# A change to a kernel

A Trainium2 kernel in raw Bass. Each change is traced through the code before it is run; then its result is given, and at the end why.

## The inputs

From the reference program:

~~~python
D_MODEL = 1024
BATCH = 1
SEQ = 256
DEPTH = 1
HG_HEADS = 4
HG_KEY_DIM = 128
HG_VAL_DIM = 128
HG_CHUNK = 64
HG_QK_W = HG_HEADS * HG_KEY_DIM
HG_V_W = HG_HEADS * HG_VAL_DIM
ATT_Q_HEADS = 8
ATT_KV_HEADS = 2
ATT_HEAD_DIM = 64
ATT_GROUP = ATT_Q_HEADS // ATT_KV_HEADS
ATT_Q_W = ATT_Q_HEADS * ATT_HEAD_DIM
ATT_KV_W = ATT_KV_HEADS * ATT_HEAD_DIM
WINDOW = 128
ATT_BLOCK = 128
ROPE_THETA = 500000.0
ROPE_DIM = ATT_HEAD_DIM // 4
N_EXPERTS = 32
TOP_K = 4
D_EXPERT = D_MODEL
SWIGLU_ALPHA = 1.702
SWIGLU_LIMIT = 7.0
MOE_BLOCK = 128
EPS = 1e-6
IN_WIDTHS = (HG_QK_W, HG_QK_W, HG_V_W, HG_V_W, ATT_Q_W, ATT_KV_W, ATT_KV_W, D_MODEL, D_MODEL)
IN_WIDTH = HG_QK_W * 2 + HG_V_W * 2 + ATT_Q_W + ATT_KV_W * 2 + D_MODEL * 2
SB_HEADS = 8
SB_HEAD_DIM = 64
SB_WIDTH = SB_HEADS * SB_HEAD_DIM
Q_BLOCK = 128
CONV_GROUPS = 8
CONV_GROUP_DIM = 64
CONV_WIDTH = CONV_GROUPS * CONV_GROUP_DIM
CONV_KSIZE = 3
N_BRANCHES = 2
N_GROUPS = 4
EXPERTS_PER_GROUP = 8
TOP_K_IN_GROUP = 2
def setup_inputs(seed=0):
    out = dict(first_inputs(seed))
    for name, value in second_inputs(seed + 1).items():
        if name != "x":
            out[name + "_2"] = value
    return out
def setup_inputs(seed=0):
    import zlib
    import numpy as np
    out = dict(_drawn_inputs(seed))
    spreads = {}
    factors = {'norm1_gain': 3.552,
     'lower_bound_logits': 4.565,
     'hg_norm_gain': 3.014,
     'q_norm_gain': 8.0,
     'k_norm_gain': 8.0,
     'attn_sinks': 30.616,
     'b_router': 17.082,
     'b_up': 31.144,
     'b_down': 37.063,
     'q_norm_g_2': 4.111,
     'k_norm_g_2': 3.646,
     'b_router_group_2': 16.838,
     'b_router_expert_2': 17.361,
     'norm2_gain': 4.813,
     'norm_ffn_g_2': 2.684}
    for name, (base, spread) in spreads.items():
        noise = np.random.default_rng([zlib.crc32(name.encode()), seed]).standard_normal(out[name].shape)
        drawn = base * np.exp(spread * noise) if base else spread * noise
        out[name] = __import__('jax').numpy.asarray(drawn.astype(out[name].dtype))
    for name, factor in factors.items():
        out[name] = (out[name] * factor).astype(out[name].dtype)
    return out
~~~

## The kernel

This version passes the check below. Parts that the changes do not touch are left out, as marked.

~~~python
import numpy as np
import concourse.bass as bass
from concourse import mybir
from contextlib import ExitStack
F32 = mybir.dt.float32
F32R = mybir.dt.float32r
I32 = mybir.dt.int32
U32 = mybir.dt.uint32
ALU = mybir.AluOpType
ACT = mybir.ActivationFunctionType
AX = mybir.AxisListType.X
P = 128
SEQ, D = 256, 1024
TT, KD = SEQ // P, D // P
# ... lines 15 to 19 left out
NE, CAP, CAP2 = 32, 64, 32
# ... lines 21 to 33 left out
_const("ident", _p == _f)
# ... lines 35 to 47 left out
for _n, _w in [("w_r1", KD * NE), ("w_r2", KD * 36), ("hg_gain", 128), ("q_gain", 64), ("k_gain", 64), ("sink", 8),
               ("b_r1", NE), ("b_r2", 36), ("q_gain2", 64), ("k_gain2", 64), ("cols", 36), ("shiftT", 8), ("scaleT", 8), ("cond", 8), ("lb", 4),
               ("one_lb", 4), ("lbd", 4), ("posf", 2), ("ss", 4), ("rs", 2), ("ang", 16), ("rn", 16), ("rr", 16), ("cos", 16),
               ("sin", 16), ("decay", 16), ("ssh", 8), ("rsh", 8), ("ssa", 32), ("rsa", 32), ("m", 16), ("nm", 16),
               ("es", 16), ("den", 16), ("cond32", KD * 32)]:
# ... lines 53 to 81 left out
def program(nc, t, out):
    ctx = ExitStack()
    with ctx:
# ... lines 85 to 87 left out
        def S(name):
            if name not in sems:
                sems[name] = ctx.enter_context(nc.semaphore(name))
            return sems[name]
# ... lines 92 to 98 left out
        hT, hT_r = sb_twice("hT", [P, KD, SEQ])
# ... lines 100 to 109 left out
        PS = ctx.enter_context(nc.psum_tensor("PS", [P, 8, 512], F32))
# ... lines 111 to 113 left out
        def sm(name, n=None):
            a, w = SMALL[name]
            return small[:, a:a + (n or w)]
# ... lines 117 to 120 left out
        ident = C("ident")
# ... lines 122 to 149 left out
        def in_block(n, blk2):
            cols_ = IN_COLS2 if blk2 else IN_COLS
            lo, cn = D * sum(c for _, c in cols_[:n]), cols_[n][1]
            return t["w_in_2" if blk2 else "w_in"][lo:lo + D * cn].rearrange("(p k n) -> p k n", p=P, k=KD)
        def unit_load(eng, u, desc, done=None):
# ... lines 155 to 161 left out
            elif kind == "in":
                src = in_block(desc[1], blk2)
                dst = slots[s][:, 0:KD * src.shape[2]].rearrange("p (k n) -> p k n", k=KD)
# ... lines 165 to 168 left out
            else:
                dst = slots[s].rearrange("p (k n) -> p k n", k=KD)
# ... lines 171 to 218 left out
        for r_ in range(len(ROUNDS)):
# ... lines 220 to 224 left out
            elif kind_of(r_) == WHOLE:
                PIECES.append((r_, True) + tuple(a[:, 0:2048].rearrange("p (k n) -> p k n", k=KD) for a in both))
            else:
                for i_ in range(2):
                    if kind_of(r_) == BY_COLS:
                        PIECES.append((r_, i_ == 1) + tuple(a.rearrange("p (k n) -> p k n", k=KD)
# ... lines 231 to 262 left out
        hT_low = ring2_r[:, 1, 2048:4096].rearrange("p (k t) -> p k t", k=KD)
# ... lines 264 to 283 left out
        hT_flat = hT[:, :, :].rearrange("p k t -> p (k t)")
# ... lines 285 to 363 left out
        M, LG, EX = rt_part(TT, NE), rt_part(TT, 36), rt_part(TT, 36)
# ... lines 365 to 371 left out
        shift_parts = rt[:, 512:768].rearrange("p (k n) -> p k n", k=KD)
# ... lines 373 to 391 left out
        def rms_end(act, n, squares, first_half, second_half):
# ... lines 393 to 399 left out
            def root(tile):
                act.wait_ge(S("mean_square"), RMS_SEEN[n] + 1 + tile)
                nc.scalar.sqrt(sm("rs")[:, tile:tile + 1], sm("ss")[:, tile:tile + 1]).then_inc(S("rms"), 1)
# ... lines 403 to 419 left out
            nc.scalar.activation(xgt.rearrange("p (i k q) -> p i k q", i=2, k=2),
                                 PS[:, 0, :].rearrange("p (i q k) -> p i k q", i=2, k=2), ACT.Copy).then_inc(S(f"{X}_xgt"), 1)
            act.wait_ge(S(f"{X}_xgT_done"), g + 1)
            nc.scalar.activation(xg1, PS[:, 0, :], ACT.Copy).then_inc(S(f"{X}_xg"), 1)
        def moe1_act(act, X, it, last):
            act.wait_ge(S(f"{X}_glu"), it + 1)
            nc.scalar.activation(sg, glu, ACT.Sigmoid, scale=1.702).then_inc(S(f"{X}_sg"), 1)
            if not last:
                moe1_act_gather(act, X, it + 1)
        def moe2_act_gather(act, X, g):
            for b in range(2):
                act.wait_ge(S(f"{X}_gath_done"), 2 * g + b + 1)
                nc.scalar.activation(xg2[:, 512 * b:512 * (b + 1)], PS[:, b, :], ACT.Copy).then_inc(S(f"{X}_xg"), 1)
        def moe2_act(act, X, it, last):
            act.wait_ge(S(f"{X}_gu_done"), 2 * it + 1)
            nc.scalar.activation(sg2, PS[:, 2, 0:256], ACT.Sigmoid).then_inc(S(f"{X}_sg"), 1)
            if not last:
                moe2_act_gather(act, X, it + 1)
            for b in range(2):
                act.wait_ge(S(f"{X}_down_done"), 2 * it + b + 1)
                nc.scalar.activation(ye2[:, 512 * b:512 * (b + 1)], PS[:, b, :], ACT.Copy).then_inc(S(f"{X}_ye"), 1)
        def mm(o, w, m, first, last):
            return nc.tensor.matmul(o, w, m, start=first, stop=last)
        def keep_warm_short(n, bank):
            for _ in range(n):
                mm(PS[:, bank, 0:P], ident, ident, True, True)
        def keep_warm(n, bank):
            for _ in range(n):
                mm(PS[:, bank, :], ident, consts[:, 0:512], True, True)
        def transpose_h(pe, n):
            for i in range(TT):
                pe.wait_ge(S("h"), H_SEEN[n] + i + 1)
                for k in range(KD):
                    c = (k % 4) * P
                    last = nc.tensor.transpose(PS[:, 4 + 2 * i + k // 4 if n != "n1" else 2 * (k // 4) + i, c:c + P], h[:, i, k * P:(k + 1) * P], ident)
                last.then_inc(S("h_transposed"), 1)
        def transpose_first(pe, n):
            pe.wait_ge(S("h"), H_SEEN[n] + 1)
            src = h if n == "n2" else z4
            for i in range(TT):
                for k in range(4):
                    last = nc.tensor.transpose(PS[:, i, k * P:(k + 1) * P], src[:, i, k * P:(k + 1) * P], ident)
            last.then_inc(S("h_transposed"), 1)
        def transpose_second(pe, i, n):
            pe.wait_ge(S("h"), H_SEEN[n] + 2 + i)
            src = h if n == "n2" else z4
# ... lines 466 to 481 stand in the diff
            mm(at_[:, 0:32], C("before"), M[:, 0, :], True, True)
            mm(at_[:, 64:96], C("ones"), M[:, 0, :], True, False)
            mm(at_[:, 64:96], C("before"), M[:, 1, :], False, True).then_inc(S("positions"), 1)
            mm(counts, C("ones"), M[:, 0, :], True, False)
            mm(counts, C("ones"), M[:, 1, :], False, True).then_inc(S("positions"), 1)
        def moe1_gather(pe, X, g, sel):
            pe.wait_ge(S(f"{X}_sel"), sel)
            for i in range(TT):
                for dh in range(2):
                    last = mm(PS[64 * dh:64 * dh + 64, 0, :], selS[:, i * CAP:(i + 1) * CAP],
                              h[:, i, 512 * dh:512 * (dh + 1)], i == 0, i == TT - 1)
            last.then_inc(S(f"{X}_gath_done"), 1)
        def moe1_gather_T(pe, X, g):
            pe.wait_ge(S(f"{X}_xgt"), g + 1)
            for c in range(4):
                last = nc.tensor.transpose(PS[:, 0, c * P:(c + 1) * P], xgt[:, c * P:(c + 1) * P], ident)
            last.then_inc(S(f"{X}_xgT_done"), 1)
        def moe1_bias(pe, X, sel):
            pe.wait_ge(S(f"{X}_sel"), sel)
            for b in range(2):
                mm(PS[:, 2 + b, :], selB, bup[:, 512 * b:512 * (b + 1)], True, False)
        def moe1_scatter(pe, X, it, by_tile=False, bias_rows=False):
            pe.wait_ge(S(f"{X}_ye"), it + 1)
            pe.wait_ge(S(f"{X}_added"), it + 1)
            for i in range(TT):
                for dh in range(2):
                    q = slice(64 * dh, 64 * dh + 64)
                    last = mm(PS[:, 4 + 2 * i + dh, :], swT[q, i * P:(i + 1) * P], ye[q, 0:512], True, not bias_rows)
                    if bias_rows:
                        last = mm(PS[:, 4 + 2 * i + dh, :], GT[:, i * P:(i + 1) * P], bdown[:, dh * 512:(dh + 1) * 512], False, True)
                if by_tile:
                    last.then_inc(S(f"{X}_scat_tile"), 1)
            if not by_tile:
                last.then_inc(S(f"{X}_scat_done"), 1)
        def moe1_pe(pe, X, it, sel, arrived, first, last, early=None, by_parts=None, bias_rows=False):
            pe.wait_ge(S(f"{X}_xgt" if by_parts else f"{X}_xg"), it + 1)
            for i in range(4):
                if by_parts and i == 1:
                    by_parts()
                    pe.wait_ge(S(f"{X}_xg"), it + 1)
                arrived(pe, i)
                w = moe1_dst(i)
                for kk in range(2):
                    c = 128 * (2 * (i % 2) + kk) + 64 * (i // 2)
                    for b in range(2):
                        for half in range(2):
                            n = half * 1024 + b * 512
                            mm_ = mm(PS[64 * half:64 * half + 64, 2 + b, :], xg1[:, c:c + CAP],
# ... lines 530 to 539 left out
            for i in range(4):
                mm_ = nc.tensor.transpose(PS[:, 1, i * P:(i + 1) * P], actb[:, i * P:(i + 1) * P], ident)
            mm_.then_inc(S(f"{X}_at_done"), 1)
            for i in range(TT):
                mm_ = nc.tensor.transpose(PS[:, 2, i * P:(i + 1) * P], selW[:, i * P:(i + 1) * P], ident)
# ... lines 545 to 548 left out
            for i in range(2):
                arrived(pe, 4 + i)
                w = moe1_dst(4 + i)
                for kk in range(4):
                    for dh in range(2):
                        c = kk * P + i * CAP
                        w_ = early_weights(early, kk, dh * 512) if i and early is not None else w[:, kk, dh * 512:(dh + 1) * 512]
                        mm_ = mm(PS[64 * dh:64 * dh + 64, 1, :], aT[:, c:c + CAP], w_, i == 0 and kk == 0, i == 1 and kk == 3)
# ... lines 557 to 563 left out
        def moe2_gather(pe, X, g):
            pe.wait_ge(S(f"{X}_sel"), 2 * g + 1)
            for k in range(KD):
                for i in range(TT):
                    last = mm(PS[:, k // 4, (k % 4) * P:(k % 4 + 1) * P], h[:, i, k * P:(k + 1) * P],
# ... lines 569 to 571 left out
        def moe2_scatter(pe, X, it, b, onto):
            pe.wait_ge(S(f"{X}_ye"), 2 * it + b + 1)
            for i in range(TT):
                last = mm(PS[:, 4 + 2 * b + i, :], swT2[:, i * P:(i + 1) * P], ye2[:, b * 512:(b + 1) * 512], not onto, not onto)
            last.then_inc(S(f"{X}_scat_done"), 1)
        def moe2_scatter_tile(pe, X, it, b, i):
            pe.wait_ge(S(f"{X}_ye"), 2 * it + b + 1)
            mm(PS[:, 4 + 2 * b + i, :], swT2[:, i * P:(i + 1) * P], ye2[:, b * 512:(b + 1) * 512], False, True)\
                .then_inc(S(f"{X}_scat_done" if i else f"{X}_scat_tile"), 1)
        def moe2_pe(pe, X, it, where, arrived, last, by_columns=False):
            pe.wait_ge(S(f"{X}_sel"), 2 * it + 2)
            pe.wait_ge(S(f"{X}_xg"), 2 * it + 1)
            for i in range(TT):
                mm_ = nc.tensor.transpose(PS[:, 0, i * P:(i + 1) * P], selW2[:, i * P:(i + 1) * P], ident)
            mm_.then_inc(S(f"{X}_swt_done"), 1)
            for i in range(2):
# ... lines 588 to 591 left out
                for k in range(KD):
                    if i == 0 and k == 4:
                        pe.wait_ge(S(f"{X}_xg"), 2 * it + 2)
                    for j in range(4):
                        q = slice(CAP2 * j, CAP2 * (j + 1))
                        mm_ = nc.tensor.matmul(PS[q, 2 + i, 0:256], xg2[:, k * P + CAP2 * j:k * P + CAP2 * (j + 1)],
                                               moe2_weights(where, 2 * i + j // 2, j % 2, k),
                                               start=k == 0, stop=k == KD - 1, tile_position=(0, CAP2 * j))
# ... lines 600 to 604 left out
            for i in range(2):
                mm_ = nc.tensor.transpose(PS[:, 2, i * P:(i + 1) * P], act2[:, i * P:(i + 1) * P], ident)
# ... lines 607 to 670 left out
        def moe1_dve(v, X, it, e, p, iota, first, last, first_pass=False):
# ... lines 672 to 721 left out
        def moe2_dve(v, X, it, quad, iota, last, onto=False):
# ... lines 723 to 745 left out
        def _(sp):
# ... lines 747 to 867 left out
            sp.wait_ge(S("x_in_sums"), 1)
# ... lines 869 to 896 left out
        def _(pool):
# ... lines 898 to 916 left out
            wr1 = sm("w_r1").rearrange("p (k n) -> p k n", k=KD)
            wr2 = sm("w_r2").rearrange("p (k n) -> p k n", k=KD)
            for ks in (slice(0, 4), slice(4, 8)):
                small_load(wr1[:, ks, :], t["w_router"][0].rearrange("(k p) n -> p k n", p=P)[:, ks, :], "ffn_params")
                small_load(wr2[:, ks, 0:4], t["w_router_group_2"][0].rearrange("(k p) n -> p k n", p=P)[:, ks, :], "ffn_params")
                small_load(wr2[:, ks, 4:36], t["w_router_expert_2"][0].rearrange("(k p) n -> p k n", p=P)[:, ks, :], "ffn_params")
# ... lines 923 to 955 left out
        def _(act):
# ... lines 957 to 971 left out
            for i in range(TT):
                A(hT[:, 4 * i:4 * i + 4, :], x[:, i, :].rearrange("p (k n) -> p k n", k=4), ACT.Square,
                  accum_out=sm("ss")[:, i:i + 1]).then_inc(S("squares"), 1)
            act.wait_ge(S("mean_square"), 1)
            nc.scalar.sqrt(sm("rs"), sm("ss")[:, 0:2]).then_inc(S("rms"), 1)
# ... lines 977 to 1084 left out
            def first_half():
                A(hT[:, 0:4, :].rearrange("p k (i n) -> p i k n", i=TT), PS[:, 0:2, :].rearrange("p i (k n) -> p i k n", n=P),
                  ACT.Copy).then_inc(S("hT_A"), 1)
            def second_half(n, i):
                act.wait_ge(S("h_transposed"), T_SEEN[n] + 2 + i)
                A(hT[:, 4:8, i * P:(i + 1) * P], PS[:, 2 + i, :].rearrange("p (k n) -> p k n", n=P), ACT.Copy)\
# ... lines 1091 to 1114 left out
            for i in range(TT):
                act.wait_ge(*((S("m1_added"), NE + 1) if i else (S("x_ready"), 4)))
                A(hT[:, 4 * i:4 * i + 4, :], x[:, i, :].rearrange("p (k n) -> p k n", k=4), ACT.Square,
                  accum_out=sm("ss")[:, i:i + 1]).then_inc(S("squares"), 1)
                act.wait_ge(S("mean_square"), 4 + i)
                nc.scalar.sqrt(sm("rs")[:, i:i + 1], sm("ss")[:, i:i + 1]).then_inc(S("rms"), 1)
# ... lines 1121 to 1171 left out
            rms_end(act, "n4", at(A2MAP, "h").rearrange("p (k t) -> p k t", k=KD), first_half, second_half)
            act.wait_ge(S("rms"), RMS_SEEN["n4"] + 3)
            A(at(A2MAP, "h", 1024, 1024).rearrange("p (k q) -> p q k", k=KD), z4[:, 1, :].rearrange("p (q k) -> p q k", k=KD),
              ACT.Copy, scale=sm("rs")[:, 1:2]).then_inc(S("hT_A"), 1)
# ... lines 1176 to 1198 left out
        def _(pe):
# ... lines 1200 to 1219 left out
            def split_tokens(r, lo=(hT_low[:, 0:4, :], hT_low[:, 4:8, :]), ready=None, after_first=None):
                o = PS[:, banks(r), :]
                def product(j, parts, first, last):
                    nk, n = parts[0][1].shape[1:3]
                    for i in range(TT):
                        for k in range(nk):
                            for m, (a, w) in enumerate(parts):
                                ins = mm(o[:, i, 0:n], a[:, k, i * P:(i + 1) * P], w[:, k, :],
# ... lines 1228 to 1236 left out
            def first_tokens():
                o = PS[:, banks(0), :]
                for n in range(2):
                    pe.wait_ge(S("hT_A" if n else "h_banks_A"), 1)
                    ks = slice(4 * n, 4 * n + 4)
                    w_up, w_low = upper(n), PIECES[n][3]
                    for m, (a, w, name, count) in enumerate(((hT_up[:, ks, :], w_up, "w_upper", n + 1),
                                                             (hT_up[:, ks, :], w_low, "w_lower" if n else "first_lower", 1),
                                                             (hT_low[:, ks, :], w_up, "hT_lower", 1))):
                        pe.wait_ge(S(name), count)
                        for i in range(TT):
                            for k in range(4):
                                last = mm(o[:, i, :], a[:, k, i * P:(i + 1) * P], w[:, k, :],
                                          n == 0 and m == 0 and k == 0, n == 1 and m == 2 and k == 3)
                    last.then_inc(S("big_done") if n else S("half_done"), 1)
            def split_cols(r, up=hT_up, lo=hT_low, between=None):
                o = PS[:, banks(r), :].rearrange("p b (c t) -> p (b c) t", c=2)
                def product(j, parts, first, last):
                    nk, nc_ = parts[0][1].shape[1], parts[0][1].shape[2] // P
                    for c in range(nc_):
                        for k in range(nk):
                            for m, (a, w) in enumerate(parts):
                                ins = mm(o[:, nc_ * j + c, :], w[:, k, c * P:(c + 1) * P], a[:, k, :],
# ... lines 1260 to 1262 left out
            def ada(n):
# ... lines 1264 to 1267 left out
                for kk in range(2):
                    k = 2 * kp + kk
                    for j in range(4):
                        last = nc.tensor.matmul(PS[32 * j:32 * j + 32, 7, :],
                                                sm("cond32")[:, 32 * k:32 * k + 32], w[:, kk, 512 * j:512 * (j + 1)],
                                                start=k == 0, stop=k == KD - 1, tile_position=(0, 32 * j))
# ... lines 1274 to 1276 left out
            nc.tensor.transpose(PS[:, 4, 0:36], rows[0:36, :], ident[0:36, 0:36]).then_inc(S("rowsT"), 1)
# ... lines 1278 to 1281 left out
            nc.tensor.transpose(PS[:, 5, 0:2], rows[64:66, :], ident[64:66, 64:66]).then_inc(S("rowsT"), 1)
# ... lines 1283 to 1286 left out
            for c in range(4):
                last = nc.tensor.transpose(PS[:, 4, c * P:(c + 1) * P], modrow[:, 0, c * P:(c + 1) * P], ident)
            last.then_inc(S("rowsT"), 1)
            keep_warm_short(6, 7)
# ... lines 1291 to 1294 left out
            keep_warm_short(6, 4)
# ... lines 1296 to 1303 left out
            for r in range(3):
                o = aux_bank()
                for j in range(2):
                    for i in range(TT):
                        last = nc.tensor.transpose(o[:, (2 * j + i) * P:(2 * j + i + 1) * P], qk[:, i, 2 * r + j, :], ident)
# ... lines 1309 to 1312 left out
            def att_score(o, hh, qtile, keys):
                q = slice(64 * (hh % 2), 64 * (hh % 2) + 64)
                return mm(o, qkT[q, hh // 2, qtile * P:(qtile + 1) * P], qkT[q, 4 + hh // 4, 0:keys], True, True)
# ... lines 1316 to 1336 left out
            for b in range(3):
                for r in range(2):
                    o = aux_bank()
                    for j in range(4):
                        last = nc.tensor.transpose(o[:, j * P:(j + 1) * P], s[:, 4 * r + j, b * P:(b + 1) * P], ident)
# ... lines 1342 to 1348 left out
            for r in range(2):
                o = aux_bank().rearrange("p (m t) -> p m t", m=2)
                for j in range(4):
                    hh = 4 * r + j
                    q, kv = slice(64 * (hh % 2), 64 * (hh % 2) + 64), slice(HD * (hh // 4), HD * (hh // 4) + HD)
                    mm(o[q, j // 2, :], vv[:, 0, kv], pT0[:, hh, :], True, False)
                    last = mm(o[q, j // 2, P:256], vv[:, 1, kv], pT1[:, hh, :], False, True)
# ... lines 1356 to 1359 left out
            for g in range(8):
                for i in range(4):
                    n = SUB * (i + 1)
                    for par in range(2):
                        hc, q0 = 2 * g + par, 64 * par
                        last = mm(o[q0:q0 + n, g, SUB * i:SUB * i + SUB], kt_view(i)[:, hc, :],
# ... lines 1366 to 1372 left out
            for i in range(TT):
                o = aux_bank()
                for hh in range(HH):
                    last = nc.tensor.transpose(o[:, hh * P:(hh + 1) * P], kd[:, hh, i * P:(i + 1) * P], ident)
                last.then_inc(S("aux_done"), 1)
            for c in range(3):
                i, q = c // 2, slice(64 * (c % 2), 64 * (c % 2) + 64)
                o = aux_bank()
                pe.wait_ge(S("hg_kdT"), i + 1)
                for hh in range(HH):
                    last = mm(o[:, hh * P:(hh + 1) * P], kdT[q, i, hh, :], vals[q, i, hh, :], True, True)
                last.then_inc(S("aux_done"), 1)
            split_cols(8)
            st = at(A1MAP, "st").rearrange("p (h t i) -> p h t i", h=HH, t=TT)
            qb = at(A1MAP, "q").rearrange("p (h t) -> p h t", h=HH)
            states = at(A1MAP, "state").rearrange("p (c h v) -> p c h v", c=3, h=HH)
            pe.wait_ge(S("hg_st"), 1)
            for i in range(TT):
                o = aux_bank()
                pe.wait_ge(S("hg_state"), 2 * i + 1)
                halves = [(2 * i + par, slice(64 * par, 64 * par + 64)) for par in range(2)]
                for hh in range(HH):
                    for c, q in halves:
                        last = mm(o[q, hh * P:(hh + 1) * P], st[q, hh, i, :], vals[q, i, hh, :], True, c == 0)
                    for c, q in halves:
                        if c:
                            last = mm(o[q, hh * P:(hh + 1) * P], qb[:, hh, c * CH:(c + 1) * CH], states[:, c - 1, hh, :],
                                      False, True)
                last.then_inc(S("aux_done"), 1)
            split_cols(9)
            o = aux_bank()
            for c in range(4):
                last = nc.tensor.transpose(o[:, c * P:(c + 1) * P], modrow[:, 1, c * P:(c + 1) * P], ident)
            last.then_inc(S("aux_done"), 1)
            pe.wait_ge(S("hg_out"), 1)
            ho = at(A1MAP, "o").rearrange("p (t h v) -> p t h v", t=TT, h=HH)
            for r in range(2):
                o = aux_bank()
                for j in range(2):
                    for i in range(TT):
                        last = nc.tensor.transpose(o[:, (2 * j + i) * P:(2 * j + i + 1) * P], ho[:, i, 2 * r + j, :], ident)
                last.then_inc(S("aux_done"), 1)
            pe.wait_ge(S("att_oT"), 2)
            split_cols(10, att_up, att_low)
            split_cols(11, att_up, att_low)
            pe.wait_ge(S("hg_oT"), 2)
            split_cols(12, oT_up, oT_low)
            split_cols(13, oT_up, oT_low)
            split_tokens(14, merged1_low, "merged_lower")
            split_tokens(15, merged1_low, None, lambda: transpose_first(pe, "n2"))
            w_r1 = sm("w_r1").rearrange("p (k n) -> p k n", k=KD)
            pe.wait_ge(S("shift_products"), 1)
            mm(PS[:, 6, 480:512], C("ones"), shift_sums, True, True).then_inc(S("logits"), 1)
# ... lines 1426 to 1436 stand in the diff
            keep_warm_short(5, 7)
            pe.wait_ge(S("m1_sel"), 1)
            for part in range(2):
                for i in (part, part + 2):
                    for k in range(2):
                        c = P * k + CAP * (i // 2)
                        for tile in range(TT):
                            last = mm(PS[:, part, c:c + CAP], h[:, tile, 256 * i + k:256 * i + 256:2],
                                      selS[:, tile * CAP:(tile + 1) * CAP], tile == 0, tile == TT - 1)
                        if i == 0 and k == 0:
                            last.then_inc(S("m1_xgT_done"), 1)
                last.then_inc(S("m1_gath_done" if part else "m1_gath_part"), 1)
            pe.wait_ge(S("b_up_split"), 1)
            moe1_bias(pe, "m1", 2)
            def gates_T():
                pe.wait_ge(S("weights"), 1)
                for i in range(TT):
                    last = nc.tensor.transpose(PS[0:NE, 6, i * P:(i + 1) * P], G[:, i, 0:NE], ident)
                last.then_inc(S("gT"), 1)
            def arrival(e, register=None):
                def arrived(pe, i):
                    if MOE1 + 6 * e + i in EARLY_UNITS:
                        pe.wait_ge(S("early"), 16 * EARLY_LOADS)
                    else:
                        if i == 5 and register is None and e in (0, EARLY[0]):
                            pe.wait_ge(S("early"), 16 * EARLY_LOADS)
                        sl, n = loaded(MOE1 + 6 * e + i)
                        pe.wait_ge(sl, n if register is None else 16 * register + (n - 16 * e))
                return arrived
            moe1_pe(pe, "m1", 0, 1, arrival(0), True, False, by_parts=gates_T)
            pe.wait_ge(S("m1_flag"), 1)
            more = pe.value_load(flag[0:1, 0:1], min_val=0, max_val=SEQ)
            def experts_up_to(e0, e1):
                with pe.Fori(e0 + 1, e1) as e:
                    moe1_pe(pe, "m1", e, e + 1, arrival(e0 + 1, e), False, False)
                moe1_pe(pe, "m1", e1, e1 + 1, arrival(e1), False, False, early=EARLY.index(e1), bias_rows=e1 == EARLY[0])
            for e0, e1 in zip((0,) + EARLY[0:3], EARLY[0:4]):
                experts_up_to(e0, e1)
            def last_experts():
                experts_up_to(EARLY[3], EARLY[4])
                with pe.Fori(EARLY[-1] + 1, NE - 1) as e:
                    moe1_pe(pe, "m1", e, e + 1, arrival(EARLY[-1] + 1, e), False, False)
                moe1_pe(pe, "m1", NE - 1, NE, arrival(NE - 1), False, True)
            with pe.If(more > CAP):
                last_experts()
                with pe.Fori(0, EXTRA) as p:
                    def again(e):
# ... lines 1484 to 1500 left out
            def mid_tokens():
                wait(pe, round_free(r - 2))
                o = PS[:, banks(r), :]
                for j in range(2):
                    ks = slice(4 * j, 4 * j + 4)
                    wu, wl = upper(M0 + j), PIECES[M0 + j][3]
                    xu, xl = hT_up[:, ks, :], hT_low[:, ks, :]
                    pe.wait_ge(S("w_upper"), M0 + j + 1)
                    for m, (i, a, w) in enumerate(((0, xu, wu), (0, xl, wu), (1, xu, wu), (0, xu, wl), (1, xu, wl), (1, xl, wu))):
# ... lines 1510 to 1515 left out
                        for k in range(4):
                            last = mm(o[:, i, :], a[:, k, i * P:(i + 1) * P], w[:, k, :],
# ... lines 1518 to 1527 left out
            for n in range(4):
                o = aux_bank()
                for j in range(2):
                    for i in range(TT):
                        last = nc.tensor.transpose(o[:, (2 * j + i) * P:(2 * j + i + 1) * P], qk2[:, i, 2 * n + j, :], ident)
# ... lines 1533 to 1535 left out
            def sb_score(m):
                o = [aux_bank() for _ in range(2)]
                for par in range(2):
                    q = slice(64 * par, 64 * par + 64)
                    mm(o[par][:, 0:256], qkT2[q, 4 + m, 0:P], qkT2[q, m, :], True, True)
                for par in range(2):
                    q = slice(64 * par, 64 * par + 64)
                    mm(o[par][:, 256:384], qkT2[q, 4 + m, P:256], qkT2[q, m, P:256], True, True).then_inc(S("aux_done"), 1)
            sb_score(0)
            split_cols(r + 6, between=lambda: sb_score(1))
            sb_score(2)
            split_cols(r + 7, between=lambda: sb_score(3))
            split_cols(r + 8)
            sp_up = at(A2MAP, "sp_up", mem=arena_r).rearrange("p (h n) -> p h n", h=8)
            sp_low = at(A2MAP, "sp", mem=arena_r).rearrange("p (h n) -> p h n", h=8)
            from_here, ones = (at(A2MAP, "sums", P * n, P, mem=arena_r) for n in range(2))
            def sb_suffixes(g):
                pe.wait_ge(S("sb_sp"), 3 + g)
                for hh in (4 * g, 4 * g + 2):
                    o = aux_bank().rearrange("p (h n) -> p h n", h=2)
                    for part in (sp_up, sp_low):
                        mm(o, from_here, part[:, hh:hh + 2, 0:256], part is sp_up, False)
                    for part in (sp_up, sp_low):
                        last = mm(o[:, :, P:256], ones, part[:, hh:hh + 2, 256:384], False, part is sp_low)
                    last.then_inc(S("aux_done"), 1)
                o = aux_bank().rearrange("p (h n) -> p h n", h=4)
                for part in (sp_up, sp_low):
                    last = mm(o, from_here, part[:, 4 * g:4 * g + 4, 256:384], part is sp_up, part is sp_low)
                last.then_inc(S("aux_done"), 1)
            sb_suffixes(0)
            split_cols(r + 9, between=lambda: sb_suffixes(1))
            pe.wait_ge(S("conv"), 1)
            split_cols(r + 10, cv_up, cv_low)
            za = at(A2MAP, "z").rearrange("p (h n) -> p h n", h=8)
            v2 = at(A2MAP, "v").rearrange("p (t d) -> p t d", t=TT)
            for n in range(2):
                pe.wait_ge(S("sb_a"), n + 1)
                o = aux_bank().rearrange("p (m t) -> p m t", m=2)
                for j in range(4):
                    hh = 4 * n + j
                    q = slice(64 * (hh % 2), 64 * (hh % 2) + 64)
                    mm(o[q, j // 2, :], v2[:, 0, hh * HD:(hh + 1) * HD], za[:, hh, 0:256], True, False)
                    last = mm(o[q, j // 2, P:256], v2[:, 1, hh * HD:(hh + 1) * HD], za[:, hh, 256:384], False, True)
                last.then_inc(S("aux_done"), 1)
            split_cols(r + 11, cv_up, cv_low)
            pe.wait_ge(S("att_oT"), 4)
            for n in range(2):
                split_cols(r + 12 + n, sb_up, hT_low[:, 0:4, :])
            for n in range(2):
                split_tokens(r + 14 + n, (merged2_low, hT_low[:, 4:8, :]), "merged_lower" if n == 0 else None,
                             lambda: transpose_first(pe, "n4"))
            w_r2 = sm("w_r2").rearrange("p (k n) -> p k n", k=KD)
# ... lines 1588 to 1604 stand in the diff
            more = pe.value_load(flag[0:1, 1:2], min_val=0, max_val=SEQ)
            def arrival2(q):
                def arrived(pe, i):
                    wait(pe, quad_loaded(q, i))
                    if (q, i) == (1, 5):
                        pe.wait_ge(S("early"), 16 * EARLY_LOADS + 16)
                return arrived
            for q in range(NQ - 1):
                moe2_pe(pe, "m2", q, q, arrival2(q), False)
            moe2_pe(pe, "m2", NQ - 1, NQ - 1, arrival2(NQ - 1), True, True)
            with pe.If(more > CAP2):
                with pe.Fori(0, EXTRA2) as p:
                    def again2(q):
                        def arrived(pe, i):
                            if i == 0:
                                pe.wait_ge(S("x2_loaded"), 96 * (NQ * p + q) + 96)
                        return arrived
                    moe2_gather(pe, "m2", NQ * (p + 1))
                    with pe.Fori(0, NQ - 1) as q:
                        moe2_pe(pe, "m2", NQ * (p + 1) + q, OVERFLOW, again2(q), False)
                    moe2_pe(pe, "m2", NQ * (p + 1) + NQ - 1, OVERFLOW, again2(NQ - 1), True)
        @block.vector
        def _(v):
            count, aux = {}, [0]
            def sig(ins, name):
                count[name] = count.get(name, 0) + 1
                ins.then_inc(S(name), 1)
                v.wait_ge(S(name), count[name])
            def L(ins):
                sig(ins, "v_step")
            def aux_bank():
                while AUX_EVAC[aux[0]] != "V":
                    aux[0] += 1
                r = aux[0]
                aux[0] += 1
                v.wait_ge(S("aux_done"), r + 1)
                return PS[:, 4 + r % 3, :]
            def begin(r):
                v.wait_ge(S("big_done"), r + 1)
                return PS[:, banks(r), :]
            TS, TV, STT, CP = V.tensor_scalar, V.tensor_tensor, V.scalar_tensor_tensor, V.tensor_copy
            sig(V.memset(modrow[:, :, :], 0.0), "modrow_zero")
            v.wait_ge(S("rowsT"), 1)
            cols = sm("cols")
            L(CP(cols, PS[:, 4, 0:36]))
            sig(TV(sm("lbd"), cols[:, 8:12], cols[:, 12:16], ALU.subtract), "cols")
            sig(CP(sm("one_lb"), sm("lbd")), "cols")
            v.wait_ge(S("sig_c"), 1)
            L(TV(sm("cond"), sm("cond"), cols[:, 0:8], ALU.mult))
            sig(CP(sm("cond32").rearrange("p (k m) -> p k m", k=KD), bc_last(sm("cond"), 32)), "cond32")
# ... lines 1655 to 1661 left out
            L(V.reciprocal(sm("rs"), sm("rs")))
            for i in range(TT):
                sig(TS(h[:, i, :], x[:, i, :], sm("rs")[:, i:i + 1], None, ALU.mult), "h")
# ... lines 1665 to 1675 left out
            for dst, turn, add in ((rr, 0.0, 0.0), (rn, 0.25, float(np.float32(np.pi / 2)))):
# ... lines 1677 to 1680 left out
                L(STT(out=dst, in0=t_, scalar=-C1, in1=ang, op0=ALU.mult, op1=ALU.add))
                L(STT(out=dst, in0=t_, scalar=-C2, in1=dst, op0=ALU.mult, op1=ALU.add))
                L(STT(out=dst, in0=t_, scalar=-C3, in1=dst, op0=ALU.mult, op1=ALU.add))
# ... lines 1684 to 1690 left out
            for j in range(2):
                CP(sm("shiftT")[:, 4 * j:4 * j + 4], mT[:, 32 * j, :])
                last = STT(out=sm("scaleT")[:, 4 * j:4 * j + 4], in0=mT[:, 64 + 32 * j, :], scalar=1.0,
# ... lines 1694 to 1696 left out
            h_full = at(A1MAP, "s", 0, 2048).rearrange("p (k t) -> p k t", k=KD)
# ... lines 1698 to 1789 left out
            for r in range(2):
                o = aux_bank().rearrange("p (h n) -> p h n", h=4)
                sig(STT(out=s[:, r:8:2, 0:P], in0=o, scalar=HD ** -0.5, in1=bc_mid(wb[:, P:256], 4),
                        op0=ALU.mult, op1=ALU.add), "aux_free_V")
            for r in range(4):
                o = aux_bank().rearrange("p (h n) -> p h n", h=2)
                h0 = 4 * (r // 2) + r % 2
                sig(STT(out=s[:, h0:h0 + 3:2, P:384], in0=o, scalar=HD ** -0.5, in1=bc_mid(wb, 2),
# ... lines 1798 to 1856 left out
            for c in range(3):
# ... lines 1858 to 1860 left out
                else:
                    for hh in range(HH):
                        last = STT(out=states[:, c, hh, :], in0=states[:, c - 1, hh, :], scalar=decay[:, 4 * hh + c:4 * hh + c + 1],
# ... lines 1864 to 1881 left out
            for g in range(8):
                c = slice(128 * g, 128 * (g + 1))
                last = STT(out=ho[:, c], in0=ho[:, c], scalar=sm("rsh")[:, g:g + 1], in1=gs[:, c], op0=ALU.mult, op1=ALU.mult)
# ... lines 1885 to 1909 left out
            L(V.reduce_sum(expert, ident.rearrange("p (a e) -> p e a", a=4), axis=AX))
# ... lines 1911 to 1926 left out
            v.wait_ge(S("bdown"), 16)
            sig(TV(bdown, bdown, G2[0:NE, :], ALU.mult), "bdown_scaled")
            v.wait_ge(S("ffn_params"), 16 * 7)
            v.wait_ge(S("row_in"), 64)
            L(STT(out=A2, in0=A2, scalar=1.0, in1=gain, op0=ALU.add, op1=ALU.mult))
            sig(V.memset(sm("ang"), 0.0), "gain_free")
            split_lower(v, 26)
            L(V.memset(rt, 0.0))
            L(V.memset(SL, 512.0))
            xt = at(A1MAP, "gates", 2048, 1024)
            c = slice(0, 512)
            o = begin(14)
            sig(TV(xt.rearrange("p (t n) -> p t n", t=TT), o, bc_mid(G1[:, c], TT), ALU.mult), "big_free_V")
            sig(TV(x[:, :, c], x[:, :, c], xt.rearrange("p (t n) -> p t n", t=TT), ALU.add), "x_ready")
            sig(TV(h[:, :, c], x[:, :, c], bc_mid(A2[:, c], TT), ALU.mult), "h")
            L(TV(shift_parts, sm("w_r1").rearrange("p (k n) -> p k n", k=KD), bc_last(sm("shiftT"), NE), ALU.mult))
            sig(V.reduce_sum(shift_sums, shift_parts.rearrange("p k n -> p n k"), axis=AX), "shift_products")
            def mean(name, tile):
                ss = sm("ss")
                v.wait_ge(S("squares"), (5 if name == "n2" else 11) + tile)
                L(TV(ss[:, tile:tile + 1], ss[:, tile:tile + 1], ss[:, 2 + tile:3 + tile], ALU.add))
                sig(TS(ss[:, tile:tile + 1], ss[:, tile:tile + 1], 1.0 / D, EPS, ALU.mult, ALU.add), "mean_square")
            def inverse_root(name, tile):
                v.wait_ge(S("rms"), RMS_SEEN[name] + 1 + tile)
                L(V.reciprocal(sm("rs")[:, tile:tile + 1], sm("rs")[:, tile:tile + 1]))
            c = slice(512, 1024)
            for i in range(TT):
                xt_i = xt[:, 512 * i:512 * (i + 1)]
                wait(v, first_tile_done(15) if i == 0 else (S("big_done"), 16))
                last = TV(xt_i, PS[:, banks(15).start + i, :], G1[:, c], ALU.mult)
                if i == 0:
                    L(last)
                else:
                    sig(last, "big_free_V")
                sig(TV(x[:, i, c], x[:, i, c], xt_i, ALU.add), "x_ready")
                sig(TV(h[:, i, c], x[:, i, c], A2[:, c], ALU.mult), "h")
                if i == 0:
                    mean("n2", 0)
            def normed(i):
                v.wait_ge(S("h_transposed"), T_SEEN["n2"] + 2 + i)
                return STT(out=h[:, i, :], in0=h[:, i, :], scalar=sm("rs")[:, i:i + 1], in1=SH2, op0=ALU.mult, op1=ALU.add)
            inverse_root("n2", 0)
            L(normed(0))
            mean("n2", 1)
            inverse_root("n2", 1)
            v.wait_ge(S("logits"), 1)
            L(TV(sm("b_r1"), sm("b_r1"), PS[:, 6, 480:512], ALU.add))
# ... lines 1974 to 1980 stand in the diff
            def largest(values, n):
                for i in range(TT):
                    last = V.max(V8[:, i, :], values[:, i, :])
                L(last)
                L(V.memset(V8[:, :, n:8], TAKEN))
                for i in range(TT):
                    last = V.match_replace(LEFT[:, i, :], V8[:, i, :], values[:, i, :], TAKEN)
                L(last)
                sig(TS(M[:, :, :], LEFT[:, :, :], TAKEN, None, ALU.is_equal), "mask")
            def weights_of_chosen():
                L(TV(G[:, :, 0:NE], EX[:, :, 4:36], M[:, :, :], ALU.mult))
                L(V.reduce_sum(ESUM, G[:, :, 0:NE], axis=AX))
            def weights_done():
                L(V.reciprocal(ESUM, ESUM))
                sig(TV(G[:, :, 0:NE], G[:, :, 0:NE], bc_last(ESUM, NE), ALU.mult), "weights")
            largest(LG[:, :, 0:NE], 4)
            sig(TV(EX[:, :, 4:36], LG[:, :, 0:NE], bc_last(V8[:, :, 0], NE), ALU.subtract), "router_arg")
            def slot_numbers(n):
                v.wait_ge(S("positions"), 2 * n - 1)
                L(STT(out=SL[:, :, 0:NE], in0=position_banks(n)[0][:, 0:64 * TT].rearrange("p (t e) -> p t e", t=TT)[:, :, 0:NE],
                      scalar=-512.0, in1=M[:, :, :], op0=ALU.add, op1=ALU.mult))
                L(TS(SL[:, :, 0:NE], SL[:, :, 0:NE], 512.0, None, ALU.add))
            def largest_count(f, m):
                v.wait_ge(S("positions"), 2 * f + 2)
                L(V.reduce_max(CMAX[:, 0:1], position_banks(f + 1)[1], axis=AX))
                sig(CP(flag[:, f:f + 1], CMAX[:, 0:1]), f"{m}_flag")
            L(normed(1))
            slot_numbers(1)
            iota0 = C("iota")[:, 0:CAP]
            moe1_select_tokens(0, iota0).then_inc(S("m1_sel"), 1)
            moe1_select_bias(0).then_inc(S("m1_sel"), 1)
            v.wait_ge(S("router_exp"), 1)
            weights_of_chosen()
            weights_done()
            moe1_select_weights(0, iota0)
            largest_count(0, "m1")
            more = v.value_load(flag[0:1, 0:1], min_val=0, max_val=SEQ)
            sig(V.memset(sm("ang"), 0.0), "m1_added")
            v.wait_ge(S("m1_gath_done"), 1)
            moe1_select_tokens(1, iota0).then_inc(S("m1_sel"), 1)
            v.wait_ge(S("gT"), 1)
            sig(CP(GT, PS[0:NE, 6, 0:256]), "gT_copy")
            moe1_dve(v, "m1", 0, 0, 0, iota0, True, False)
            with v.Fori(1, NE - 1) as e:
                moe1_dve(v, "m1", e, e, 0, iota0, False, False)
            moe1_dve(v, "m1", NE - 1, NE - 1, 0, iota0, False, True, first_pass=True)
            with v.If(more > CAP):
# ... lines 2028 to 2038 left out
            ss, rs = sm("ss"), sm("rs")
            for i in range(TT):
# ... lines 2041 to 2043 left out
                L(V.reciprocal(rs[:, i:i + 1], rs[:, i:i + 1]))
                sig(STT(out=h[:, i, :], in0=x[:, i, :], scalar=rs[:, i:i + 1], in1=gain, op0=ALU.mult, op1=ALU.mult), "h")
# ... lines 2046 to 2090 left out
            def scores(m):
                for hh in (2 * m, 2 * m + 1):
                    o = aux_bank()
                    sig(STT(out=z3[:, hh, :], in0=o[:, 0:384], scalar=HD ** -0.5, in1=strict, op0=ALU.mult, op1=ALU.add), "aux_free_V")
# ... lines 2095 to 2102 left out
            for m in range(4):
# ... lines 2104 to 2108 left out
                L(STT(out=cv3[:, m, :], in0=cu[:, m, 1:257], scalar=w[1], in1=cv3[:, m, :], op0=ALU.mult, op1=ALU.add))
                L(STT(out=cv3[:, m, :], in0=cu[:, m, 2:258], scalar=w[2], in1=cv3[:, m, :], op0=ALU.mult, op1=ALU.add))
# ... lines 2111 to 2117 left out
            for g in range(2):
                c = slice(1536 * g, 1536 * (g + 1))
                v.wait_ge(S("sb_ln"), g + 1)
                sig(STT(out=sp_[:, c], in0=z[:, c], scalar=0.0, in1=sp_[:, c], op0=ALU.max, op1=ALU.add), "sb_sp")
# ... lines 2122 to 2190 left out
            L(TS(h[:, 0, :].rearrange("p (k q) -> p q k", k=KD), z4[:, 0, :].rearrange("p (q k) -> p q k", k=KD),
                 sm("rs")[:, 0:1], None, ALU.mult))
            mean("n4", 1)
            v.wait_ge(S("rms"), RMS_SEEN["n4"] + 2)
            V.reciprocal(sm("rs")[:, 1:2], sm("rs")[:, 1:2]).then_inc(S("rms"), 1)
            v.wait_ge(S("rms"), RMS_SEEN["n4"] + 3)
            logits(3, "b_r2", 36)
            groups = LG[:, :, 0:4]
# ... lines 2199 to 2203 left out
            for i in range(TT):
                last = STT(out=INSIDE[:, i, :].rearrange("p (g e) -> p g e", g=4), in0=bc_last(LOST[:, i, :], 8), scalar=NEG,
                           in1=LG[:, i, 4:36].rearrange("p (g e) -> p g e", g=4), op0=ALU.mult, op1=ALU.add)
# ... lines 2207 to 2271 left out
~~~

## The check

Each version is built for the chip and then run in the instruction-level simulator with its race detector on. The run must end, and the outputs must be finite and agree with the reference within bounds. A version can fail by a data race, a semaphore race, a deadlock, NaN or inf, wrong values, a read of memory that it has not written, or a refusal by the build. The simulator fills memory that was never written with NaN and refuses most reads of bytes that still belong to an earlier tile.

## Change 1, to the kernel above

~~~diff
--- before.py
+++ after.py
@@ -466,16 +466,16 @@
             for k in range(4):
                 last = nc.tensor.transpose(PS[:, 2 + i, k * P:(k + 1) * P], src[:, i, (4 + k) * P:(5 + k) * P], ident)
             last.then_inc(S("h_transposed"), 1)
-        def router_mm(w, ne, i, ks):
+        def router_bank(n, i):
+            return (4 if n == 2 else 0) + i
+        def router_mm(n, w, ne, i, ks):
             for k in ks:
-                last = mm(PS[:, 4 + i, 0:ne], hT[:, k, i * P:(i + 1) * P], w[:, k, :], k == 0, k == KD - 1)
+                last = mm(PS[:, router_bank(n, i), 0:ne], hT[:, k, i * P:(i + 1) * P], w[:, k, :], k == 0, k == KD - 1)
             return last
         def position_banks(n):
             return (PS[:, 5, :], PS[:, 4, 128:160]) if n == 1 else (PS[:, 3, :], PS[:, 2, 128:160])
-        def x_to_sums(b):
-            for i in range(TT):
-                last = mm(PS[:, 4 + 2 * b + i, :], ident, x[:, i, 512 * b:512 * (b + 1)], True, False)
-            return last
+        def x_to_sums(b, i):
+            return mm(PS[:, 4 + 2 * b + i, :], ident, x[:, i, 512 * b:512 * (b + 1)], True, False)
         def positions_mm(pe, n):
             pe.wait_ge(S("mask"), int(n[1]) // 2)
             at_, counts = position_banks(int(n[1]) // 2)
@@ -1426,11 +1426,11 @@
             transpose_second(pe, 0, "n2")
             pe.wait_ge(S("hT_A"), 2)
             for i in range(TT):
-                router_mm(w_r1, NE, i, range(4))
+                router_mm(2, w_r1, NE, i, range(4))
             transpose_second(pe, 1, "n2")
             for i in range(TT):
                 pe.wait_ge(S("hT_A"), 3 + i)
-                last = router_mm(w_r1, NE, i, range(4, KD))
+                last = router_mm(2, w_r1, NE, i, range(4, KD))
             last.then_inc(S("logits"), 1)
             keep_warm_short(8, 7)
             positions_mm(pe, "n2")
@@ -1588,17 +1588,17 @@
             transpose_second(pe, 0, "n4")
             pe.wait_ge(S("hT_A"), 7)
             for i in range(TT):
-                router_mm(w_r2, 36, i, range(4))
+                router_mm(3, w_r2, 36, i, range(4))
             transpose_second(pe, 1, "n4")
             for i in range(TT):
                 pe.wait_ge(S("hT_A"), 8 + i)
-                last = router_mm(w_r2, 36, i, range(4, KD))
+                last = router_mm(3, w_r2, 36, i, range(4, KD))
             last.then_inc(S("logits"), 1)
             pe.wait_ge(S("x_ready"), X_SEEN["n4"] + 3)
-            x_to_sums(1)
-            keep_warm_short(4, 1)
+            for b, i in ((1, 0), (1, 1), (0, 0)):
+                x_to_sums(b, i)
             positions_mm(pe, "n4")
-            x_to_sums(0).then_inc(S("x_in_sums"), 1)
+            x_to_sums(0, 1).then_inc(S("x_in_sums"), 1)
             pe.wait_ge(S("hT_A"), 10)
             moe2_gather(pe, "m2", 0)
             pe.wait_ge(S("m2_flag"), 1)
@@ -1974,7 +1974,7 @@
             def logits(n, name, ne):
                 v.wait_ge(S("logits"), n)
                 for i in range(TT):
-                    last = STT(out=LG[:, i, 0:ne], in0=PS[:, 4 + i, 0:ne], scalar=sm("rs")[:, i:i + 1], in1=sm(name),
+                    last = STT(out=LG[:, i, 0:ne], in0=PS[:, router_bank(n, i), 0:ne], scalar=sm("rs")[:, i:i + 1], in1=sm(name),
                                op0=ALU.mult, op1=ALU.add)
                 L(last)
             logits(2, "b_r1", NE)
~~~

### Trace

1. Diff by hunk.
 - `router_bank(n, i)` is new: 4+i for n=2, i otherwise. `router_mm` takes `n` and writes `PS[:, router_bank(n, i), 0:ne]`. `x_to_sums(b, i)` is now one matmul into bank 4+2b+i.
 - The n2 router calls pass 2, giving banks 4 and 5.
 - The n4 router calls pass 3, giving banks 0 and 1 with 36 columns. After the `x_ready` wait come x sums into banks 6, 7 and 4; `keep_warm_short(4, 1)` goes; after `positions_mm` one sum goes into bank 5 and carries `x_in_sums`.
 - DVE `logits` reads `router_bank(n, i)`.

2. Names and arguments. `router_bank` sits in `program` beside `router_mm`, so the `pe` and `v` bodies both see it. DVE calls are `logits(2, "b_r1", NE)` and `logits(3, "b_r2", 36)`. These give banks 4, 5 and then 0, 1, equal to what PE passes. The argument doubles as the semaphore count: `shift_products` gives logits 1, the n2 router 2, the n4 router 3. Counts and banks agree. The four printed `router_mm` calls have the new signature, and `x_to_sums` has no printed caller with the old one.

3. n2 route. Banks 4+i as before, same k order and same increments. Nothing differs there.

4. Are banks 0 and 1 free when the n4 router starts? Their last writer is `transpose_first(pe, "n4")`, `PS[:, i, k * P:(k + 1) * P]`, on PE itself. The reader is ACT's `first_half`, which copies `PS[:, 0:2, :]` into `hT[:, 0:4, :]` and increments `hT_A`. PE does `pe.wait_ge(S("hT_A"), 7)` before the first router matmul. In n2 the waits are 2, then 3 and 4; in n4 they are 7, then 8 and 9, then 10. So 7 is the n4 first half. The router also needs `hT[:, 0:4]` from that same copy, so a wrong count would already be a data fault. The PE write at bank 0 cannot meet the ACT read.

5. Is the accumulation group left intact? For i=0, k=0..3 go into bank 0 with start at k=0; for i=1, into bank 1. Then `transpose_second(pe, 1, "n4")` writes `PS[:, 2 + i, ...]`, bank 3. Then k=4..7 for i=0 continue in bank 0 after `hT_A` 8, and for i=1 in bank 1 after 9. The Trainium skill's PSUM page says a first matmul clears written bits over the whole 2 KiB bank in the quadrants written. No first matmul or transpose enters bank 0 or 1 between the halves, so k=4 adds to the sum of k=0..3. The old transpose data beyond column 36 is not read as logits.

6. Does anything overwrite banks 0 and 1 before DVE has read them? After `last.then_inc(S("logits"), 1)` PE writes 6, 7 and 4, then `positions_mm` writes `PS[:, 3, :]` and `PS[:, 2, 128:160]`, then bank 5. The old `keep_warm_short(4, 1)` would have put an identity product over bank 1 while DVE read it; it is removed in the same hunk, and it held no wait. The next writer is `moe2_gather`, `PS[:, k // 4, ...]`, banks 0 and 1. It begins with `pe.wait_ge(S(f"{X}_sel"), 2 * g + 1)`. The first m2 selection is formed from slots, which need the positions; those wait on `mask`, and `mask` comes after the DVE instruction `L(last)` in `logits`, which waits for its own completion. The two logits reads are on one in-order DVE queue, and the second's signal follows the first. The line that issues the m2 selection is left out, but slot numbers depend on `positions`, which PE sends after the mask. The order logits read, mask, positions, selection, gather holds.

7. Could ACT meet PE or DVE in banks 0 and 1? ACT's other n4 work in PSUM is `second_half` on bank 2+i; the scaled copy of `z4` is in SBUF. Its next use of banks 0 and 1 is `moe2_act_gather`, behind `m2_gath_done`. DVE reads 0 and 1 while PE is in 6, 7 and 4: different banks. Closed.

8. Bank 4 is now written before the mask wait. Who else touches it then? Formerly DVE read n4 logits there, so the earlier write would have raced; that read has moved to bank 0. Earlier users are aux banks `PS[:, 4 + r % 3, :]`. The last aux products are the `sb_a` ones, and their evacuation precedes `pe.wait_ge(S("att_oT"), 4)`, which stands before rounds r+12 to r+15. The former router wrote banks 4 and 5 at an earlier point in PE order, under the same waits, so dropping that write takes no edge away. The sums in 4 now come later than that write did. Banks 6 and 7 are written at the same place as before.

9. Is x complete when `x_to_sums(0, 0)` reads `x[:, 0, 0:512]`? The wait is `X_SEEN["n4"] + 3`. In the printed n2 form, three `x_ready` increments cover the first 512 columns of both tiles, then each tile's second half. The n4 DVE lines for this are left out, but the old `x_to_sums(1)` read the later half under this same wait, and the first half is produced by an earlier round. Does anything write x before the read? `sp.wait_ge(S("x_in_sums"), 1)` guards the reuse, and the increment stays on the last of four sums. The tensor engine page states that matmuls start and complete in program order, so the signal covers all four reads.

10. Do the sums survive until the scatter? Each is a full 512-column start=True matmul in its own bank, 4 to 7. Printed `moe2_pe` writes bank 0 and bank 2+i for i of 0 and 1, and transposes into bank 2; gather uses 0 and 1. No first matmul falls in 4 to 7 before `moe2_scatter_tile` adds with start=False. The seeds keep their bits.

11. Operand legality and waits. Router outputs are `[128, 36]` fp32 within one bank; the DVE STT takes only one tensor from PSUM. No wait is removed and none added, so no cycle appears: PE reaches `positions_mm` after one extra matmul that needs nothing new from DVE. `x_in_sums` is still incremented once.

12. Weighing. No fault remains. The riskiest access is the router write to banks 0 and 1, closed before it by `pe.wait_ge(S("hT_A"), 7)` and after it by the mask-to-selection chain. The early write of bank 4 is safe because `logits(3, ...)` no longer reads there. The forecast is that the version passes.

Verdict before the run: it passes the check (chance of passing: 93 in 100).

### Result

The version passed the check. It also gave the right result on a Trainium2 chip.

## Why change 1 passed

A near version failed with a data race:

~~~text
PsumBankConflict: PSUM bank conflict (core 0): DVE READ(PS) and the earlier PE WRITE(PS) both use PSUM bank 4, partitions 0-31, and nothing orders them: the earlier instruction is PE instruction #4846 and engine DVE is only synchronized with PE instructions through #4843.
Prior Instruction I-6203 :  PE Matmult out=[dt.float32@PS_set+2048:[[4096, 128], [1, 512]]] in=[dt.float32@x_set:[[2048, 128], [1, 512]], dt.float32@consts_set:[[1112, 128], [1, 128]]] start_tensor_calc=True stop_tensor_calc=False tile_size=(128, 128) tile_position=(0, 0) 
[cut]
~~~

From that version to this one:

~~~diff
--- before.py
+++ after.py
@@ -467,7 +467,9 @@
                 last = nc.tensor.transpose(PS[:, 2 + i, k * P:(k + 1) * P], src[:, i, (4 + k) * P:(5 + k) * P], ident)
             last.then_inc(S("h_transposed"), 1)
-        def router_mm(w, ne, i, ks):
+        def router_bank(n, i):
+            return (4 if n == 2 else 0) + i
+        def router_mm(n, w, ne, i, ks):
             for k in ks:
-                last = mm(PS[:, 4 + i, 0:ne], hT[:, k, i * P:(i + 1) * P], w[:, k, :], k == 0, k == KD - 1)
+                last = mm(PS[:, router_bank(n, i), 0:ne], hT[:, k, i * P:(i + 1) * P], w[:, k, :], k == 0, k == KD - 1)
             return last
         def position_banks(n):
@@ -1425,9 +1427,9 @@
             pe.wait_ge(S("hT_A"), 2)
             for i in range(TT):
-                router_mm(w_r1, NE, i, range(4))
+                router_mm(2, w_r1, NE, i, range(4))
             transpose_second(pe, 1, "n2")
             for i in range(TT):
                 pe.wait_ge(S("hT_A"), 3 + i)
-                last = router_mm(w_r1, NE, i, range(4, KD))
+                last = router_mm(2, w_r1, NE, i, range(4, KD))
             last.then_inc(S("logits"), 1)
             keep_warm_short(8, 7)
@@ -1587,9 +1589,9 @@
             pe.wait_ge(S("hT_A"), 7)
             for i in range(TT):
-                router_mm(w_r2, 36, i, range(4))
+                router_mm(3, w_r2, 36, i, range(4))
             transpose_second(pe, 1, "n4")
             for i in range(TT):
                 pe.wait_ge(S("hT_A"), 8 + i)
-                last = router_mm(w_r2, 36, i, range(4, KD))
+                last = router_mm(3, w_r2, 36, i, range(4, KD))
             last.then_inc(S("logits"), 1)
             pe.wait_ge(S("x_ready"), X_SEEN["n4"] + 3)
@@ -1973,5 +1975,5 @@
                 v.wait_ge(S("logits"), n)
                 for i in range(TT):
-                    last = STT(out=LG[:, i, 0:ne], in0=PS[:, 4 + i, 0:ne], scalar=sm("rs")[:, i:i + 1], in1=sm(name),
+                    last = STT(out=LG[:, i, 0:ne], in0=PS[:, router_bank(n, i), 0:ne], scalar=sm("rs")[:, i:i + 1], in1=sm(name),
                                op0=ALU.mult, op1=ALU.add)
                 L(last)
~~~

The weak spot is the third x sum, `x_to_sums(0, 0)`, moved before `positions_mm(pe, "n4")`. It overwrites all 512 columns of bank 4 before PE waits for `mask`. In the near version `router_mm` still wrote `PS[:, 4 + i, 0:ne]` and `logits(3, "b_r2", 36)` still read bank 4.

The message's write starts at element 2048, which is 4 × 512, so bank 4; its operands are `x` at offset 0 and `ident`, start true, stop false: exactly `x_to_sums(0, 0)`. The DVE read is not printed; it is likely the `logits` instruction for tile 0. DVE is synchronized through PE #4843, likely the last router matmul carrying `logits`; three sums on stands #4846, the third in the list.

`return (4 if n == 2 else 0) + i` is what holds it: the n4 router and its DVE read both sit in banks 0 and 1, apart from sums in 6, 7 and 4. `pe.wait_ge(S("hT_A"), 7)` comes before the router writes there, and `mask`, awaited in `positions_mm`, before the gather reuses them. Removing `keep_warm_short(4, 1)` keeps PE off bank 1 meanwhile.

The deciding rule, in the message and the Trainium skill's PSUM page, is that two engines must be ordered per bank and quadrant, not per address.

The trace in hindsight. Step 8 decided it: bank 4, "now written before the mask wait", is safe since the logits read "has moved to bank 0"; steps 4 and 6 close the new banks. One false count: step 11 says "one extra matmul" before `positions_mm`. There is one more x sum, but with the four warm-up matmuls gone the total falls from six to three.

Steps 4 (that 7 is the n4 first half), 7, 8 (aux evacuation), 9 (n4 `x_ready`) and 10 (no other start in banks 4 to 7) lean partly on left-out lines; the passing simulator run found no fault there, and the chip run gave the right result.

To carry over. When a PSUM write is moved ahead of a semaphore wait, list every other engine's access to that bank which the wait ordered, and check that each has moved to another bank or quadrant or is still ordered before the write.
